# A change to a kernel

A Trainium2 kernel in Tile. Each change is traced through the code before it is run; then its result is given, and at the end why.

## The inputs

From the reference program:

~~~python
D_MODEL = 1024
BATCH = 1
SEQ = 256
DEPTH = 2
CTX_LEN = 256
GRID_W = 64
S5_WIDTH = 512
S5_GROUP = 16
S5_GROUPS = S5_WIDTH // S5_GROUP
S5_STATE = 64
DT_MIN = 1e-3
DT_MAX = 1e-1
MLA_HEADS = 8
MLA_NOPE = 64
MLA_ROPE = 32
MLA_V = 64
MLA_Q_RANK = 384
MLA_KV_RANK = 256
MLA_SCALE = (MLA_NOPE + MLA_ROPE) ** -0.5
WIN_Q_HEADS = 8
WIN_KV_HEADS = 2
WIN_GROUP = WIN_Q_HEADS // WIN_KV_HEADS
WIN_HEAD_DIM = 64
WINDOW = 128
BLOCK = 128
WIN_SCALE = WIN_HEAD_DIM ** -0.5
N_BRANCH = 3
BRANCH_WIDTH = 512
N_EXPERTS = 16
EXPERT_FF = 1024
CAPACITY_FACTOR = 2
ROPE_BASE = 10000.0
LN_EPS = 1e-6
NEG_INF = -1e30
ALPHA = (2 * DEPTH) ** 0.25
BETA = (8 * DEPTH) ** -0.25
IN_SIZES = (S5_WIDTH, MLA_Q_RANK, MLA_KV_RANK, MLA_ROPE,
            WIN_Q_HEADS * WIN_HEAD_DIM, WIN_KV_HEADS * WIN_HEAD_DIM, WIN_KV_HEADS * WIN_HEAD_DIM,
            N_BRANCH * D_MODEL)
D_IN = sum(IN_SIZES)
IN_POINTS = tuple(int(p) for p in np.cumsum(IN_SIZES)[:-1])
~~~

The reference program's inputs, by name, type and shape:

~~~text
x: float32 [1, 256, 1024]
c: float32 [1, 1024]
ctx: float32 [1, 256, 1024]
c_ctx: float32 [1024]
w_ada: float32 [2, 1024, 6144]
b_ada: float32 [2, 6144]
w_in: float32 [2, 1024, 5024]
s5_lam_re: float32 [2, 2, 32, 64]
s5_lam_im: float32 [2, 2, 32, 64]
s5_log_dt: float32 [2, 2, 32]
s5_b_re: float32 [2, 2, 32, 64, 16]
s5_b_im: float32 [2, 2, 32, 64, 16]
s5_c_re: float32 [2, 2, 32, 16, 64]
s5_c_im: float32 [2, 2, 32, 16, 64]
s5_d: float32 [2, 512]
s5_w_glu: float32 [2, 512, 512]
s5_b_glu: float32 [2, 512]
mla_q_norm: float32 [2, 384]
mla_w_uq: float32 [2, 384, 768]
mla_kv_norm: float32 [2, 256]
mla_w_ukv: float32 [2, 256, 1024]
win_sink: float32 [2, 8]
w_branch: float32 [2, 3, 512, 1024]
w_out: float32 [2, 1024, 1024]
ln1_g: float32 [2, 1024]
ln1_b: float32 [2, 1024]
ln2_g: float32 [2, 1024]
ln2_b: float32 [2, 1024]
w_router: float32 [2, 1024, 16]
w_gate: float32 [2, 16, 1024, 1024]
w_up: float32 [2, 16, 1024, 1024]
w_down: float32 [2, 16, 1024, 1024]
~~~

## The kernel

This version passes the check below. Parts that the changes do not touch are left out, as marked.

~~~python
import math
import numpy as np
import concourse.bass as bass
from concourse import mybir
F32 = mybir.dt.float32
F32R = mybir.dt.float32r
AF = mybir.ActivationFunctionType
OP = mybir.AluOpType
AX = mybir.AxisListType
PSUM = bass.MemoryType.PSUM
D = 1024
KT = 8
# ... lines 13 to 84 left out
class Arena:
# ... lines 86 to 90 left out
    def alloc(self, name, want, low=False):
# ... lines 92 to 94 left out
        while i < self.n:
            if self.stamp[i] is None:
# ... lines 97 to 99 left out
            while j < self.n and self.stamp[j] is not None:
                j += 1
            for at in range(i, j - need + 1):
                edge = (at == i) + (at + need == j)
                key = (0, -at) if low == "top" else (0, at) if low else (max(self.stamp[at:at + need]), -edge, -at)
                if best is None or key < best[0]:
                    best = (key, at)
            i = j
        if best is None:
# ... lines 109 to 127 left out
    def free(self, *names):
        self.t += 1
        for name in names:
            at, need = self.live.pop(name)
            self.stamp[at:at + need] = [self.t] * need
            self.used -= need
class Net:
# ... lines 135 to 139 left out
    def buf(self, name, cols, low=False, at=None):
        return self.A.alloc(name, cols, low) if at is None else self.A.alloc_at(name, at, cols)
    def free(self, *names):
        self.A.free(*names)
    def rot(self, name, cols, n, low=False, at=None):
        bufs = [self.buf(f"{name}#{i}", cols, low, None if at is None else at + cols * i) for i in range(n)]
        at = [0]
        def nxt():
            at[0] += 1
            return bufs[(at[0] - 1) % n]
        return nxt
    def unrot(self, **names):
        for name, n in names.items():
            self.free(*[f"{name}#{i}" for i in range(n)])
    def ps(self, tag, shape=(128, 512)):
        bufs = {"mm": 2, "F": 1, "ad": 1, "tp": 2, "sc": 2}[tag]
        self.uid += 1
        return self.psum.tile(list(shape), F32, tag=tag, bufs=bufs, name=f"{tag}{self.uid}")
    def acc4(self):
        return [self.ps(tag) for tag in ("mm", "mm", "F", "ad")]
    def fill(self, *gens):
        self.fillq += gens
    def tick(self, us):
        self.debt += us
        while self.debt > 0 and self.fillq:
# ... lines 165 to 167 left out
    def step(self):
        try:
            us = next(self.fillq[0])
            self.debt -= us
            self.ada_debt += us * self.ADA[self.l]
        except StopIteration:
            self.fillq.pop(0)
        while self.adaq and self.ada_debt > 0:
            try:
                self.ada_debt -= next(self.adaq[0])
            except StopIteration:
                self.adaq.pop(0)
    def drain(self, ada=False):
        while self.fillq:
            self.step()
        while ada and self.adaq:
            for _ in self.adaq.pop(0):
                pass
# ... lines 186 to 188 left out
    def copy(self, out, in_, eng=None):
        if eng is None:
# ... lines 191 to 205 left out
    def dump(self, name, ap):
        if self.dbg is not None and (name in self.dbg or "*" in self.dbg):
# ... lines 208 to 261 left out
        for h in range(2):
            v.scalar_tensor_tensor(y[:, hs[h]], P[h], nm, gb[:, 0, hs[h]], op0=OP.add, op1=OP.mult)
        if not again:
            v.scalar_tensor_tensor(x, y, r, gb[:, 1], op0=OP.mult, op1=OP.add)
            return
        v.scalar_tensor_tensor(x, y, r, gb[:, 1], op0=OP.mult, op1=OP.add, accum_out=nm)
        v.tensor_scalar(nm, nm, -1.0 / D, None, op0=OP.mult)
        nc.scalar.activation(y, x, AF.Square, bias=nm, accum_out=sq)
        v.tensor_scalar(sq, sq, 1.0 / D, EPS, op0=OP.mult, op1=OP.add)
        self.pow_(r2, sq, self.mhalf)
        return nm, r2
    def ln_final(self, out, x, nm, r2):
        nc = self.nc
        nb = self.small.tile([128, 1], F32, name="nbias", bufs=4)
        nc.vector.tensor_tensor(nb, nm, r2, op=OP.mult)
        nc.vector.tensor_scalar(out[:, 0:512], x[:, 0:512], nm, r2, op0=OP.add, op1=OP.mult)
        nc.scalar.activation(out[:, 512:], x[:, 512:], AF.Identity, bias=nb, scale=r2)
    def ada_start(self):
        nc = self.nc
        ct = self.small.tile([128, KT * 2], F32, name="ct", bufs=1)
        self.load(ct, self.ins["c2"])
        th = self.small.tile([128, KT * 2], F32, name="cth", bufs=1)
        nc.scalar.activation(th, ct, AF.Tanh, scale=0.5)
        nc.vector.memset(self.sc, 0.0)
        nc.vector.scalar_tensor_tensor(th, th, 1.0, ct, op0=OP.add, op1=OP.mult)
        nc.vector.tensor_scalar(self.sc.rearrange("p (k s) -> p k s", s=32)[:, :, 0:2],
                                th.rearrange("p (k s) -> p k s", s=2), 0.5, None, op0=OP.mult)
    def ada_first(self, l, own, tiles):
        nc = self.nc
        v = nc.vector
        bt, two = own[:, 512:528].rearrange("p (m k) -> p m k", m=2), own[:, 528:530]
        v.tensor_scalar(bt[:, 1], bt[:, 1], 1.0, None, op0=OP.add)
        v.tensor_reduce(two, self.c("idn").rearrange("p (j s) -> p s j", j=4)[:, 0:2], axis=AX.X, op=OP.add)
        scv = self.sc.rearrange("p (k s) -> p k s", s=32)
        for b in range(KT):
            pt = self.ps("sc")
            for r in range(2):
                for j in range(4):
                    k = 4 * r + j
                    self.mm(pt[32 * j:32 * j + 32, 0:256], scv[:, k, :], tiles[b][:, 256 * k:256 * k + 256], r == 0, r == 1)
            R = own[:, 256 * (b % 2):256 * (b % 2) + 256]
            self.copy(R, pt[:, 0:256], "v")
            for m in range(2):
                self.mm(pt[:, 256 + 2 * m:258 + 2 * m], R[:, 128 * m:128 * m + 128], two, True, True)
            v.tensor_tensor(self.modT[l % 2][:, 0:2, b], pt[:, 256:260].rearrange("p (m s) -> p m s", m=2),
# ... lines 307 to 317 stand in the diff
            ws = []
            for h in range(2):
                ws.append(self.astg())
                self.load(ws[h], src[k, :, 1024 * h:1024 * h + 1024])
            for h in range(2):
                for j in range(4):
                    i = self.mm(pt[32 * j:32 * j + 32, 256 * h:256 * h + 256], scv[:, k, :],
                                ws[h][:, 256 * j:256 * j + 256], k == 0 and h == 0, k == KT - 1)
                    if inorder or k == 0 and h + j:
                        self.tc.keep_in_program_order(i)
            yield 1.6
        nc.vector.tensor_tensor(R, pt, R, op=OP.add)
        tp = self.ps("tp")
        for b in range(4):
            self.tr(tp[:, b * 128:(b + 1) * 128], R[:, b * 128:(b + 1) * 128])
        tv = tp.rearrange("p (b jj jm s) -> p jj jm b s", b=4, jj=2, jm=2)
        for jj in range(2):
            m = 2 * g + jj
            dst = self.modT[l % 2][:, m].rearrange("p (jm b) s -> p jm b s", jm=2)
            self.nc.vector.tensor_copy(dst, tv[:, jj, :, :, 0:2])
            if m in (1, 4):
                nc.vector.tensor_scalar(self.modT[l % 2][:, m], self.modT[l % 2][:, m], 1.0, None, op0=OP.add)
        yield 0.0
    def mod_row(self, l, m, s, dst, scale=1.0):
        mt = self.modT[l % 2][:, m, :, s]
        parts = self.small.tile([128, 2, KT], F32R, name="modparts", bufs=1)
        self.put(parts, mt)
        for h in range(2):
            pt = self.ps("sc")
            for k in range(4):
                for r in range(2):
                    row = parts[:, r, 4 * h + k:4 * h + k + 1].to_broadcast([128, 128])
                    self.mm(pt[:, 128 * k:128 * k + 128], row, self.idnr, r == 0, r == 1)
            self.nc.scalar.activation(dst[:, h * 512:(h + 1) * 512], pt, AF.Copy, scale=scale)
    def split(self, hi, lo, src, pool=True):
        nc = self.nc
        nc.scalar.activation(hi, src, AF.Copy)
        self.n_sp = getattr(self, "n_sp", 0) + 1
        eng = nc.gpsimd if pool and self.n_sp % 3 == 0 else nc.vector
        eng.tensor_tensor(lo, src, hi.bitcast(F32), op=OP.subtract)
    def put(self, dst, src):
        self.nc.scalar.activation(dst[:, 0], src, AF.Copy)
        self.nc.vector.tensor_tensor(dst[:, 1], src, dst[:, 0].bitcast(F32), op=OP.subtract)
    def mm3(self, out, a, b, start, stop):
        (ah, al), (bh, bl) = a, b
# ... lines 363 to 368 left out
    def branch_parts(self, l, b, oT, q0):
# ... lines 370 to 378 left out
        self.free(f"o{b}_{l}")
        return eh, el
    def wload(self, src, a, n):
        st = self.stg()[:, :a * n].rearrange("p (a n) -> p a n", a=a)
        self.load(st, src)
        return st
    def wsplit(self, st, a, n, scale=None):
        h = a // 2
        parts = []
        for i in range(2):
            w = self.R.tile([128, 2, 512], F32R, name="wc", bufs=self.NWC)
            hi, lo = [w[:, r, :h * n].rearrange("p (a n) -> p a n", a=h) for r in range(2)]
            src = st[:, h * i:h * i + h]
            if scale is not None:
                self.n_sc = getattr(self, "n_sc", 0) + 1
                eng = self.nc.vector if self.n_sc % 2 == 0 else self.nc.gpsimd
                eng.tensor_tensor(src, src, scale[:, h * i:h * i + h], op=OP.mult)
            self.split(hi, lo, src, scale is None)
            parts += [(hi[:, k], lo[:, k]) for k in range(h)]
        def get(k, c=slice(None)):
            return parts[k][0][:, c], parts[k][1][:, c]
        return get
    def wchunk(self, src, a, n):
        return self.wsplit(self.wload(src, a, n), a, n)
    def modulated_split(self, l, x, in_place, step, stats):
        nc = self.nc
        mt = self.modT[l % 2]
        xns = {}
        for t in range(4):
            xns[t] = x[t] if in_place[t] else self.buf(f"xn{t}", D)
            if t in stats:
                self.ln_final(xns[t], x[t], *stats[t])
            else:
                self.ln_apply(xns[t], x[t], "va"[t % 2])
        step(None, None)
        hh, hl = [self.block(f"h{r}", F32R).rearrange("p (k n) -> p k n", k=KT) for r in range(2)]
        part = lambda k, c: (hh[:, k, c], hl[:, k, c])
        tmps = self.rot("htmp", 512, 3)
        units = [(k, s) for k in range(KT) for s in range(2)] if l == 0 else [(k, s) for s in range(2) for k in range(KT)]
        for u in range(0, 16, 2):
            (k, s), (k1, s1) = units[u:u + 2]
            next(self.first, None)
            if s1 and k1 > 2 and k1 % 2:
                step(part, (k1 - 3) // 2)
            tp, h = self.ps("tp"), tmps()
            for i, (k, s) in enumerate(units[u:u + 2]):
                for t in range(2):
                    self.tr(tp[:, 256 * i + 128 * t:256 * i + 128 * t + 128], xns[2 * s + t][:, k * 128:(k + 1) * 128])
            for i, (k, s) in enumerate(units[u:u + 2]):
                c = slice(256 * i, 256 * i + 256)
                scale, shift = mt[:, 1, k, s:s + 1], mt[:, 0, k, s:s + 1]
                nc.scalar.activation(hh[:, k, 256 * s:256 * s + 256], tp[:, c], AF.Identity, bias=shift, scale=scale)
                nc.vector.tensor_scalar(h[:, c], tp[:, c], scale, shift, op0=OP.mult, op1=OP.add)
            if s != units[u][1]:
                hi, lo = hh[:, k], hl[:, k]
            else:
                c = slice(256 * s, 256 * s + 256)
                h = h.rearrange("p (k n) -> p k n", k=2)
# ... lines 437 to 443 stand in the diff
    def s5_setup(self, l, S, NP):
        nc = self.nc
        v, g = nc.vector, nc.gpsimd
        S["rho"] = rho = self.small.tile([128, 32], F32, name="s5rho", bufs=1)
        S["fr"] = self.small.tile([128, 32], F32, name="s5fr", bufs=1)
        big = max(23 * 32, 256 * (NP + 1), 1024)
        ws, wt, used = self.buf("s5ws", big), self.buf("s5wt", 320 * NP + 1152), [0]
        def part(n):
            used[0] += n
            return wt[:, used[0] - n:used[0]]
        prm = part(96).rearrange("p (a n) -> p a n", a=3)
        self.load(prm, self.ins["s5_prm"][l])
        dsk = part(16)[:, 0:4]
        self.load(dsk, self.ins["s5_dk"][l])
        cb = [part(64 * NP).rearrange("p (r d j h) -> p r d j h", r=2, d=2, j=NP),
              part(64 * NP).rearrange("p (r d j h) -> p r d j h", r=2, d=2, j=NP)]
        def load_part(j0):
            for t, n in zip(cb, ("s5_b", "s5_c")):
                for r_ in range(2):
                    self.load(t[:, r_], self.ins[n][l].rearrange("p (r d j h) -> p r d j h", r=2, d=2, j=16)
                              [:, r_, :, j0:j0 + NP])
        n = [0]
        W = ws[:, 0:23 * 32]
        def t32():
            n[0] += 1
            return W[:, 32 * (n[0] - 1):32 * n[0]]
        lr, li, ld = prm[:, 0], prm[:, 1], prm[:, 2]
        keep = [lambda i: i]
        tt = lambda o, a, b, op: keep[0](v.tensor_tensor(o, a, b, op=op))
        gt = lambda o, a, b, op: keep[0](g.tensor_tensor(o, a, b, op=op))
        dt, x, mag, th, kk, r = t32(), t32(), t32(), t32(), t32(), t32()
        g.tensor_tensor(dt, self.econst.to_broadcast([128, 32]), ld, op=OP.pow)
        tt(x, lr, dt, OP.mult)
        g.tensor_tensor(mag, self.econst.to_broadcast([128, 32]), x, op=OP.pow)
        tt(th, li, dt, OP.mult)
        v.tensor_scalar(kk, th, 1.0 / TWO_PI, MAGIC, op0=OP.mult, op1=OP.add)
        v.tensor_scalar(kk, kk, MAGIC, None, op0=OP.subtract)
        v.scalar_tensor_tensor(r, kk, -C1, th, op0=OP.mult, op1=OP.add)
        v.scalar_tensor_tensor(r, kk, -C2, r, op0=OP.mult, op1=OP.add)
        v.scalar_tensor_tensor(r, kk, -C3, r, op0=OP.mult, op1=OP.add)
        v.tensor_scalar(r, r, 3.1415925, -3.1415925, op0=OP.min, op1=OP.max)
        sn, sh = t32(), t32()
        nc.scalar.activation(sn, r, AF.Sin)
        nc.scalar.activation(sh, r, AF.Sin, scale=0.5)
        cm1, ai, cmag, am1, ar = t32(), t32(), t32(), t32(), t32()
# ... lines 489 to 527 left out
        yield
# ... lines 529 to 545 left out
        kp = self.ps("sc")
        kpv = kp.rearrange("p (q d c) -> p q d c", q=4, d=2)
        CEf = [t.rearrange("p d j e h -> p d j (e h)") for t in CE]
        for j0 in range(0, 16, NP):
# ... lines 550 to 565 left out
            for d in range(2):
# ... lines 567 to 589 left out
                yield
# ... lines 591 to 605 left out
            yield
            BZ = ws[:, 0:128 * NP].rearrange("p (r d j c) -> p r d j c", r=2, d=2, j=NP)
            g.memset(BZ, 0.0)
            for g2 in range(2):
                rows = slice(64 * g2, 64 * g2 + 64)
                for r_ in range(2):
                    self.copy(BZ[rows, r_, :, :, 16 * g2:16 * g2 + 16], BB[rows, r_], "v" if r_ else "a")
# ... lines 613 to 620 left out
            yield
# ... lines 622 to 632 left out
        mps = [self.ps("sc") for _ in range(2)]
        for x_ in range(2):
            for s in range(4):
                for jp in range(2):
                    rows = slice(64 * jp, 64 * jp + 64)
                    mpv = mps[jp].rearrange("p (x q c) -> p x q c", x=2, q=4)
                    lo = (3 - s) * 16
                    self.mm(mpv[:, x_], sel[rows, s, x_, :], KXf[rows, :, lo:lo + 64], s == 0, s == 3)
        for jp in range(2):
            self.copy(MM[jp].rearrange("p x q c -> p (x q c)"), mps[jp])
        self.free("s5ws", "s5wt")
        self.dump(f"s5rho{l}", rho)
        yield
    def s5_product(self, l):
        src = lambda kc: self.w_in(l, 0, 512)[:, 2 * kc:2 * kc + 2]
        chunk = lambda kc: self.wsplit(self.early.pop(0) if self.early else self.wload(src(kc), 2, 512), 2, 512)
# ... lines 649 to 662 left out
    def s5_inputs(self, l, pts):
# ... lines 664 to 677 left out
        self.free("s5X")
        return U
    def s5_main(self, l, U, S, tick, full):
# ... lines 681 to 701 left out
        def turns(*bufs):
            at = [0]
            def nxt():
                at[0] += 1
                return bufs[(at[0] - 1) % len(bufs)]
            return nxt
# ... lines 708 to 716 left out
        angs = turns(*[part(516) for _ in range(1 if full else 2)])
# ... lines 718 to 733 left out
        def head(m):
            Z = Zb[m % NB]
            TC, TS = tabs[m]
            for d in range(2):
                V = self.ps("sc").rearrange("p (a r c) -> p a r c", a=2, r=2)
                us = slice(0, 128) if d == 0 else slice(64, 192)
                for r_ in range(2):
                    for (a, g2) in ((0, 0), (1, 1), (1, 0), (0, 1)):
                        rows = hi_ if g2 else lo_
                        self.mm(V[rows, a, r_], BM[r_][d][rows, 2 * m + a], U[rows, m, a, us], True, True)
# ... lines 744 to 771 left out
        def tail(m):
            St = Sb[m % NB]
            Yt = Ys()[:, :2 * NC].rearrange("p (a c) -> p a c", a=2)
            yv = [self.ps("mm") for _ in range(2)]
            jp, q = m % 2, m // 2
            def step(n, a, g2):
                rows = hi_ if g2 else lo_
                if n == 0:
                    self.mm(yv[a][rows, 0:NC], MM[jp][rows, a, q], U[rows, m, a, 128 - NC:128], True, False)
                else:
                    d, r_ = divmod(n - 1, 2)
                    e0 = 16 if d == 0 else 0
                    self.mm(yv[a][rows, 0:NC], CEf[r_][rows, d, 2 * m + a, e0:e0 + 64], St[rows, a, d, r_],
# ... lines 785 to 810 left out
        self.free("s5U", *parts)
        return Y
    def s5_glu(self, l, Y, full):
# ... lines 814 to 823 left out
        for f in range(4):
# ... lines 825 to 837 left out
            self.free("ga", "gy")
        self.free("s5Y")
        oT = self.buf(f"o0_{l}", 2048, low=True).rearrange("p (f n) -> p f n", f=4)
        for f in range(4):
            pt = self.ps("mm")
            for k in range(4):
                self.mm(pt[:, :N], wg[:, k, f * 128:(f + 1) * 128], G[:, k], k == 0, k == 3)
            tg = self.buf("gt", N)
            nc.scalar.activation(tg, pt[:, :N], AF.Tanh, scale=0.25, bias=bgl[:, f:f + 1])
# ... lines 847 to 849 left out
            self.free("gt")
        self.free("s5G", "wglu")
# ... lines 852 to 855 left out
    def proj_tok(self, l, h, full):
# ... lines 857 to 859 left out
        for Z, n in ((ZB, 416), (ZA, 384)):
            pts = self.acc4()
            for kc in range(4):
                ks = slice(2 * kc, 2 * kc + 2)
                st = self.stg()[:, :2 * n].rearrange("p (a n) -> p a n", a=2)
# ... lines 865 to 878 left out
    def rms(self, Z, tts, nf):
        nc = self.nc
        for t in tts:
# ... lines 882 to 885 left out
            self.free("sq")
# ... lines 887 to 903 left out
    def softmax(self, sc, P, scale, sink=None):
        nc = self.nc
        v = nc.vector
        na = int(sc.shape[1])
        st = self.small.tile([128, 8], F32, name="smst", bufs=6)
        mx, sm, ri = st[:, 0:na], st[:, 2:2 + na], st[:, 4:4 + na]
        if sink is None:
            v.tensor_reduce(mx, sc, axis=AX.X, op=OP.max)
            v.tensor_scalar(mx, mx, -scale, None, op0=OP.mult)
        else:
            v.tensor_reduce(mx, sc, axis=AX.X, op=OP.max)
# ... lines 915 to 919 left out
        for a in range(na):
            nc.scalar.activation(P[:, a], sc[:, a], AF.Exp, scale=scale, bias=mx[:, a:a + 1],
                                 accum_out=sm[:, a:a + 1])
        if sink is not None:
# ... lines 924 to 954 left out
    def mla_branch(self, l, Z, full, tick, early):
# ... lines 956 to 988 left out
        self.free("krsw")
# ... lines 990 to 997 left out
        for t in range(4):
            V[t] = self.buf(f"V{t}", 512, True)
            pt = self.ps("mm")
            for k in range(2):
                self.mm3(pt, at(kvT, k, slice(t * 128, t * 128 + 128)), w(k), k == 0, k == 1)
            self.copy(V[t], pt)
        self.free("KR", *[f"ZA{t}" for t in Z[0]], *[f"ZB{t}" for t in Z[1]])
        oT = self.buf(f"o1_{l}", 2048, low=True).rearrange("p (f n) -> p f n", f=4)
        self.softmax_buffers(full)
        tmps = self.rot("qat", 256, 2, True)
        for hp in range(4):
            st = self.stg().rearrange("p (a n) -> p a n", a=8)
# ... lines 1010 to 1028 left out
            for a in range(2):
                P = self.pl().rearrange("p (a n) -> p a n", a=2)
                for qt in range(2):
                    qc = 256 - q0 + qt * 128
                    sc = self.ps("sc")
                    self.mm3(sc[:, 0:256], two(QB[a], slice(qc, qc + 128)), two(KH[a], slice(0, 256)), True, True)
                    self.mm3(sc[:, 256:512], two(QA[a], slice(qt * 128, qt * 128 + 128)), two(KH[a], slice(256, 512)),
                             True, True)
                    self.softmax(sc[:, None, :], P[:, qt:qt + 1], MLA_SCALE)
# ... lines 1038 to 1041 left out
            if full:
                for a in range(2):
                    sc = self.ps("sc").rearrange("p (a n) -> p a n", a=2)
                    for qt in range(2):
                        self.mm3(sc[:, qt], two(QB[a], slice(qt * 128, qt * 128 + 128)), two(KH[a], slice(0, 256)),
                                 True, True)
                    P = self.pc().rearrange("p (a n) -> p a n", a=2)
                    self.softmax(sc, P, MLA_SCALE)
# ... lines 1050 to 1055 left out
        self.unrot(qat=2)
        self.free(*[f"V{t}" for t in range(4)])
# ... lines 1058 to 1060 left out
    def softmax_buffers(self, full):
        self.pl, self.ptl = self.rot("Pl", 1024, 3, True), self.rot("PTl", 1024, 2, True)
        if full:
            self.pc, self.ptc = self.rot("Pc", 512, 2, True), self.rot("PTc", 512, 2, True)
    def softmax_buffers_free(self, full):
        self.unrot(Pl=3, PTl=2)
        if full:
            self.unrot(Pc=2, PTc=2)
    def win_proj(self, l, h, full):
# ... lines 1070 to 1076 left out
        rows = [slice(0, 64), slice(64, 128)]
        def put_heads(dst, src):
            for a in range(2):
                nc.scalar.activation(dst[rows[a], a], src[rows[a]], AF.Copy)
                v.tensor_tensor(dst[rows[1 - a], a], src[rows[a]], dst[rows[a], a].bitcast(F32), op=OP.subtract)
        kf = self.buf("wkf", 512)
        def rope(dst, src, two=True):
            pp = self.ps("sc")
            for r in rows:
# ... lines 1086 to 1093 left out
            self.free("wr1", "wr2")
        pt = self.ps("F")
        w = self.wchunk(self.w_in(l, 1696, 1824), KT, 128)
        for k in range(KT):
            self.mm3(pt, w(k), h(k, slice(0, 512)), k == 0, k == KT - 1)
        kp = self.buf("wkp", 512)
        self.copy(kp, pt, "a")
# ... lines 1101 to 1108 left out
        for f in range(4):
            pt = self.ps("mm" if f % 2 == 0 else "F")
            w = self.wchunk(self.w_in(l, 1184 + f * 128, 1312 + f * 128), KT, 128)
            for k in range(KT):
                self.mm3(pt[:, q0:], w(k), h(k, slice(q0, 512)), k == 0, k == KT - 1)
            put_heads(QP[:, f], pt[:, q0:])
            self.copy(kp[:, 0:256], pt[:, 256:], "a")
            rope(QR[:, f], kp[:, 0:256])
        self.free("wkf", "wkp")
        return QP, QR, KW
    def win_branch(self, l, Z, QP, QR, KW, full, tick):
# ... lines 1120 to 1124 left out
        rows = [slice(0, 64), slice(64, 128)]
        def score(out, q, k, a, qc, kc, stop):
            self.mm(out, q[rows[a], a, qc], k[rows[a], 1 - a, kc], True, False)
            self.mm(out, q[:, a, qc], k[:, a, kc], False, stop)
        pv = lambda t: t.rearrange("p (a n) -> p a n", a=2)
        for hp in range(4):
            kv = hp // 2
            vals = [[Z[1][t][:, 288 + 64 * kv:352 + 64 * kv] for t in range(4)]] * 2
            Ps = [pv(self.pl()) for _ in range(2)]
            for qt in range(2):
# ... lines 1135 to 1137 left out
                sc = [self.ps("sc"), self.ps("sc")]
                for a in range(2):
                    score(sc[a][:, 0:256], QP[:, hp], KW[:, kv], a, qc, slice(0, 256), True)
                for a in range(2):
                    score(sc[a][:, 256:512], QR[:, hp], KW[:, kv], a, qs, slice(256, 512), False)
                for a in range(2):
                    self.mm(sc[a][:, off:off + 128], *((self.maskr, self.idnr) if qt else (self.idnr, self.maskr)), False, True)
                for a in range(2):
                    self.softmax(sc[a][:, None, :], Ps[a][:, qt:qt + 1], WIN_SCALE, sk[:, 2 * hp + a:2 * hp + a + 1])
# ... lines 1147 to 1149 left out
            if full:
                sc = [self.ps("sc").rearrange("p (a n) -> p a n", a=2) for _ in range(2)]
                for qt in range(2):
                    for a in range(2):
                        score(sc[a][:, qt], QP[:, hp], KW[:, kv], a, slice(qt * 128, qt * 128 + 128), slice(0, 256), True)
                for a in range(2):
                    Pc.append(pv(self.pc()))
                    self.softmax(sc[a], Pc[a], WIN_SCALE, sk[:, 2 * hp + a:2 * hp + a + 1])
# ... lines 1158 to 1171 left out
    def branch(self, l, b, d2, o, q0, use, tags="FF"):
# ... lines 1173 to 1175 left out
        for _ in range(self.FEED_BRANCH[l]):
            self.feed()
        for i in range(2):
# ... lines 1179 to 1183 left out
            yield 2.6 * (512 - q0) / 512
    def gates(self, l, h, b, TG, q0):
        for dt in range(KT):
            self.gate(l, h, b, dt, TG[:, dt], q0)
            yield 5.1 * (512 - q0) / 512
    def branches(self, l, b, o, mT, q0):
        def use(dt, pp):
            self.nc.vector.scalar_tensor_tensor(mT[:, dt], mT[:, dt], 1.0, pp, op0=OP.add, op1=OP.mult)
        for d2 in range(4):
            yield from self.branch(l, b, d2, o, q0, use)
    def gated(self, l, h, b, o, mT, q0, scale, tag="FF", TG=None, tags="FF"):
# ... lines 1195 to 1202 left out
        for d2 in range(4):
            for dt in (2 * d2, 2 * d2 + 1):
                if TG is None:
                    tgs[dt] = self.tgs()
                    self.gate(l, h, b, dt, tgs[dt], q0, tag[dt % 2])
                    yield 5.1 * (512 - q0) / 512
                else:
                    tgs[dt] = TG[:, dt]
            yield from self.branch(l, b, d2, o, q0, use, tags)
# ... lines 1212 to 1216 left out
    def out_proj(self, l, m, s, q0, m2, x):
        mh, ml = m
        wsrc = self.ins["w_out"][l].rearrange("(k p) n -> p k n", p=128)
        pts = [self.ps(tag) for tag in (("mm", "mm", "tp", "tp") if s else ("sc", "sc", "F", "ad"))]
# ... lines 1221 to 1224 left out
        for k in range(KT):
            w = self.wload(wsrc[:, k].rearrange("p (a n) -> p a n", a=2), 2, 512)
            for _ in range(self.FEED_OUT[l][k]):
# ... lines 1228 to 1235 left out
    def out_norm(self, l, pts, x, s, gb):
        st = self.norm
        for i in range(2):
            t = 2 * s + i
            st[t] = self.ln_affine(pts[2 * i:2 * i + 2], x[t], self.xn[t], gb, True, "va"[i])
            self.dump(f"x1_{l}_{t}", x[t])
# ... lines 1242 to 1252 left out
    def expert_ring(self, l):
# ... lines 1254 to 1270 left out
        def issue(n, behind=False):
            for _ in range(min(n, len(ready), 192 - at[0])):
# ... lines 1273 to 1275 left out
                name, ap = tiles[at[0]] = ready.pop(0)
# ... lines 1277 to 1280 left out
        def weight(i):
            while at[1] < i:
                name, ap = tiles.pop(at[1])
# ... lines 1284 to 1286 left out
                elif name in self.A.live:
                    self.free(name)
# ... lines 1289 to 1293 left out
    def router(self, l, wr, streams):
        v = self.nc.vector
        mt = self.modT[l % 2]
        pt = self.ps("sc")
# ... lines 1298 to 1303 left out
        for k in range(KT):
            self.mm(pt[:, 0:32 * ns], self.ones1.to_broadcast([128, 128]), rw[:, k].rearrange("p s a e -> p (s a e)"),
                    k == 0, k == KT - 1)
        row = self.buf("rrow", 64, True, self.T["rrow"])
        v.tensor_copy(row[:, 0:32 * ns], pt[:, 0:32 * ns])
        for n, s in enumerate(streams):
            self.rrow[s] = row[:, 32 * n:32 * n + 32].rearrange("p (a e) -> p a e", a=2)
    def scores(self, l, s, x, n, AFF, tags):
# ... lines 1312 to 1316 left out
        hts = self.rot("mht", 512, 2, at=self.T["mht"])
# ... lines 1318 to 1328 left out
        self.unrot(mht=2)
# ... lines 1330 to 1347 left out
        self.free("rls")
    def choose(self, l, AFF, NS):
# ... lines 1350 to 1378 left out
        self.free("raff", "rtk", "rrow", "rw")
# ... lines 1380 to 1385 left out
    def gather(self, l, xn, XS, g, ks=range(KT)):
# ... lines 1387 to 1389 left out
        for k in ks:
            pt = self.ps("F" if k % 2 else "ad")
            for n, s in streams:
                for i in range(2):
                    t = 2 * s + i
                    self.mm(pt[:, 128 * n:128 * n + 128], xn[t][:, k * 128:(k + 1) * 128],
                            self.OH[t].rearrange("p e c -> p (e c)"), i == 0, i == 1)
            for n, s in streams:
                src = pt[:, 128 * n:128 * n + 128].rearrange("p (e c) -> p e c", c=32)
# ... lines 1399 to 1404 left out
    def moe(self, l, x, xn, full, weight, XS, nxt):
# ... lines 1406 to 1410 left out
        M = 32 * NS
# ... lines 1412 to 1414 left out
        for e in range(16):
            xe = XS[e // 4 % 2][:, :, e % 4]
            gu = [self.ps("sc"), self.ps("sc")]
# ... lines 1418 to 1429 left out
            if e == 8:
                self.free(*[f"{n}{t}" for t in tts for n in ("mxn", "oh")])
                self.OH = {}
                if nxt is not None:
                    self.S = {}
                    self.setup = self.s5_setup(nxt, self.S, 4)
            elif e > 8 and nxt is not None:
                for _ in range(3):
                    next(self.setup, None)
            if e == 0:
                weight(8)
                m5, eth, eht = [self.buf(k, NF, at=self.T[k]) for k in ("m5", "eth", "eht")]
                pt = self.ps("mm")
                for c in range(CT):
                    for i in range(NS):
                        rows = slice(M * c + 32 * i, M * c + 32 * i + 32)
                        for k in range(NF // 128):
                            row = self.modT[l % 2][:, 5, c * (NF // 128) + k, i + 2 - NS:i + 3 - NS].to_broadcast([128, 32])
                            self.mm(pt[rows, 128 * k:128 * k + 128], row, self.c("idn"), True, True)
                self.copy(m5, pt[:, :NF], "a")
# ... lines 1450 to 1475 left out
            if e % 4 == 3:
# ... lines 1477 to 1480 left out
                for n in range(NS):
# ... lines 1482 to 1488 left out
                    scat = lambda pt, i, h, start: self.mm(pt, CM[:, i * 128:(i + 1) * 128], YS[n][:, halves[h]], start, True)
# ... lines 1490 to 1493 left out
                    if e < 15:
                        for i, t in enumerate(two):
                            for h, hs in enumerate(halves):
                                pt = self.ps(("F", "ad")[h])
                                scat(pt, i, h, True)
                                v.tensor_tensor(x[t][:, hs], x[t][:, hs], pt, op=OP.add)
                        continue
                    for i, t in enumerate(two):
                        pts[t] = [self.ps(tag) for tag in (("F", "ad"), ("sc", "sc"), ("tp", "tp"), ("mm", "mm"))[2 * n + i]]
# ... lines 1503 to 1509 left out
        self.free("m5", "rwt", "cm", *[f"ys{n}" for n in range(NS)], "eth", "eht", "slots")
        return pts
    def finish(self, l, x, pts, again):
        gb = self.ln_rows(l, 2)
        for t in pts:
            y = self.buf(f"yt{t}", D)
            self.stats[t] = self.ln_affine(pts[t], x[t], y, gb, again, "va"[t % 2])
            self.free(f"yt{t}")
            self.dump(f"x2_{l}_{t}", x[t])
        self.free("lngb")
    def build(self, layers=(0, 1), stop=None):
        tc, nc = self.tc, self.nc
        self.dbg_out = {}
        self.fillq, self.adaq, self.debt, self.ada_debt = [], [], 0.0, 0.0
        with tc.tile_pool(name="main", bufs=1) as main, \
                tc.tile_pool(name="small", bufs=1) as small, \
                tc.tile_pool(name="ps", bufs=1, space=PSUM) as psum:
            self.small, self.psum, self.main = small, psum, main
            self.sc = main.tile([128, KT * 32], F32, name="silu_c")
# ... lines 1529 to 1541 left out
            self.adarow = [self.buf(f"ada{i}", 512, low=True) for i in range(2)]
# ... lines 1543 to 1547 left out
            next(self.setup)
            self.stg = self.rot("stg", 1024, 4, True)
            own = self.buf("adafirst", 532)
            self.load(own[:, 512:528].rearrange("p (m k) -> p m k", m=2), self.ins["b_t"])
            for t in range(4):
                self.load(x[t], self.xin(t))
            tiles = []
            for i in range(3):
                big = self.block(f"big{i}", F32)
                tiles += [big[:, c:c + 2048] for c in range(0, int(big.shape[1]), 2048)]
            tiles += [self.block(f"extra{i}", F32)[:, 0:2048] for i in range(2)] + [late[:, 0:2048]]
            for k in range(KT):
                self.load(tiles[k], self.ins["w_ada"][layers[0], 0, k])
                if k in (1, 3):
                    kc = len(self.early)
                    self.early.append(self.wload(self.w_in(layers[0], 0, 512)[:, 2 * kc:2 * kc + 2], 2, 512))
            self.first = self.ada_first(layers[0], own, tiles)
            for l in layers:
                self.layer(l, x, 1 if l == 0 and 1 in layers else None)
            for t in (2, 3):
                self.load(self.out[0, (t - 2) * 128:(t - 1) * 128], x[t])
    def take_late(self, n):
        late = self.late = self.buf("late", 4096, at=self.LATE)
        bufs = [late[:, i:i + 1024] for i in range(4096 - 1024 * n, 4096, 1024)]
        if n < 4:
            self.adarow = [late[:, 0:512], late[:, 512:1024]]
        at = [0]
        def nxt():
            at[0] += 1
            return bufs[(at[0] - 1) % n]
        self.astg = nxt
        return late
    def xin(self, t):
        return self.ins["ctx" if t < 2 else "x"][0, (t % 2) * 128:(t % 2) * 128 + 128]
    def layer(self, l, x, nxt):
        tc, nc = self.tc, self.nc
        full = l == 0
        self.l = l
        q0 = 0 if full else 256
        N = 512 - q0
        with tc.tile_pool(name=f"parts{l}", bufs=1, reuse_waits="tile") as self.R:
            if l:
                self.stg = self.rot("stg", 1024, 3, at=20288)
            step, pts = self.s5_product(l)
            if full:
                self.load(self.const[:, 128:], self.ins["const"][:, 128:])
                self.load(self.buf("round", 192), self.ins["round"])
            h = self.modulated_split(l, x, [full or t < 2 for t in range(4)], step, self.stats)
            self.free(*[f"x{t}" for t in range(4 if full else 2)])
            if full:
                nc.scalar.activation(self.round[:, 0:128], self.c("idn"), AF.Copy)
                nc.scalar.activation(self.round[:, 128:], self.A.at("round", 192), AF.Copy)
                self.free("round")
            U = self.s5_inputs(l, pts)
            for _ in self.setup:
                pass
            S = self.S
            Z = self.proj_tok(l, h, full)
# ... lines 1606 to 1612 stand in the diff
                tg2 = self.buf("tg2", KT * N, True).rearrange("p (k n) -> p k n", k=KT)
                self.fill(self.gates(l, h, 2, tg2, q0))
            Y = self.s5_main(l, U, S, 4.2 if full else 4.1, full)
            o0 = self.s5_glu(l, Y, full)
            self.drain()
            QP, QR, KW = self.win_proj(l, h, full)
            o0 = self.branch_parts(l, 0, o0, q0)
            if not full:
                weight, grow, self.feed = self.expert_ring(l)
                grow(blocks=[(self.block("big2", F32), 192), (self.block("extra1", F32)[:, 0:2048], 192)])
            self.fill(self.branches(l, 0, o0, mT, q0))
            self.tgs = self.rot("tg", N, 3, True)
            early = self.mla_early(l, Z, full)
            o2 = self.win_branch(l, Z, QP, QR, KW, full, 5.2 if full else 2)
            self.drain()
            o2 = self.branch_parts(l, 2, o2, q0)
            self.fill(self.gated(l, h, 2, o2, mT, q0, 0.25, TG=None if full else tg2))
            if not full:
                tg1 = self.buf("tg1", KT * N, True).rearrange("p (k n) -> p k n", k=KT)
                self.fill(self.gates(l, h, 1, tg1, q0))
            o1 = self.mla_branch(l, Z, full, 13 if full else 6.5, early)
            self.drain()
            o1 = self.branch_parts(l, 1, o1, q0)
            T = self.T = self.PLACES[l]
            if full:
                weight, grow, self.feed = self.expert_ring(l)
                grow(*T["E"], blocks=[(self.block(f"big{i}", F32), 100) for i in range(3)], hold=True)
            else:
                self.free("tg2")
                grow(T["E0"], blocks=[(self.block(f"h{r}", F32), 192) for r in range(2)])
                grow(T["E1"], blocks=[(self.block("big1", F32), 192)], hold=True)
                grow(*T["E2"], hold=True)
            self.fill(self.gated(l, h, 1, o1, mT, q0, 1.0, ("mm", "F"), TG=None if full else tg1,
                                 tags=("sc", "sc") if full else ("F", "mm")))
            self.drain(True)
            self.dump(f"modT{l}", self.modT[l % 2].rearrange("p m k s -> p (m k s)"))
            self.unrot(tg=3)
            if full:
                self.free("ada0", "ada1")
            else:
                self.free("tg1")
            if full:
                for t in range(4):
                    x[t] = self.buf(f"x{t}", D, at=D * ((t + 2) % 4))
                    self.load(x[t], self.xin(t))
# ... lines 1658 to 1662 left out
            self.free("mT", "late")
# ... lines 1664 to 1679 left out
            self.free("wr")
# ... lines 1681 to 1683 left out
            self.unrot(stg=4 if full else 3)
            if full:
                grow(*T["F1"], blocks=[(self.block(f"extra{r}", F32)[:, 0:2048], 160) for r in range(2)])
                grow(blocks=[(self.block(f"h{r}", F32), 192) for r in range(2)])
            else:
                grow(*T["F1"], blocks=[(self.block("extra0", F32)[:, 0:2048], 192), (self.block("big0", F32), 192)])
            self.feed = lambda: None
        with tc.tile_pool(name=f"late{l}", bufs=1, reuse_waits="tile") as pool:
            NS = 2 if full else 1
            xs = pool.tile([128, 2048 * NS], F32, name="xs")
            XS = xs.rearrange("p (g k e c) -> p g k e c", g=2, k=KT, e=4)
            XS = [XS[:, g] for g in range(2)]
            grow(blocks=[] if full else [(pool.tile([128, 2048], F32, name="more"), 192)],
                 single=[xs[:, 2048:]] if full else [])
            self.free(*[f"m2{s}" for s in m2])
            grow(*T["F2"])
            AFF = self.buf("raff", 64 * NS, at=T["raff"]).rearrange("p (t s e) -> p t s e", t=2, s=NS)
            nc.gpsimd.memset(AFF, 0.0)
            for s in ((1, 0) if full else (1,)):
                self.out_norm(l, pts[s], x, s, gb)
                if s == 2 - NS:
                    self.free("lngb")
                    grow(*T["F3"])
                tags = ("sc", "sc", "F", "ad") if NS == 1 or not s else ("tp", "tp")
                self.scores(l, s, x, s + NS - 2, AFF, tags)
            self.free(*[f"x{t}" for t in tts])
            grow(*T["F4"])
            self.choose(l, AFF, NS)
            grow(*T["F5"])
            pts = self.moe(l, x, self.xn, full, weight, XS, nxt)
            self.T = {}
            tts = (0, 1, 2, 3) if full else (2, 3)
            self.free(*[n for n in self.A.live if n[0] in "EF"])
            self.take_late(3)
            self.finish(l, x, pts, nxt is not None)
    ARENA_COLS = 27456
    LATE = 23360
    BLOCKS = dict(h0=4096, h1=4096, big0=4096, big1=4096, big2=2048, extra0=2064, extra1=2064)
    PLACES = [dict(E=((21312, 172), (19264, 172), (17152, 160)), E3=((15104, 160),), raff=9216, wr=9344, rls=9472, rw=9600,
                   rrow=10112, slots=10240, mxn=(10496, 11520, 12544, 13568), oh=14592, lngb1=23360, m2=25408, mht=8192,
                   eth=23360, eht=23872, m5=24384, rwt=24896, cm=25152, ys=25408,
                   F1=((4096, 192), (6144, 192)), F2=(), F3=(), F4=((0, 0), (2048, 0)), F5=((8192, 192),)),
              dict(E0=(7168, 192), E1=(13312, 192), E2=((15360, 192), (9216, 192), (11264, 192)),
                   E3=((2048, 192), (5120, 192)),
                   raff=19200, wr=18944, rls=19072, rw=19264, rrow=19520, slots=18688, mxn=(17408, 4096), oh=18432,
                   lngb1=23360, m2=24384, mht=20288, eth=23360, eht=23616, m5=23872, rwt=24128, ys=24384, cm=18944,
# ... lines 1730 to 1735 stand in the diff
    f = lambda n: np.ascontiguousarray(np.asarray(inputs[n]))
    a = {}
    for n in ("x", "ctx", "w_in", "s5_w_glu", "win_sink", "w_branch", "w_out", "ln1_g", "ln1_b",
              "ln2_g", "ln2_b", "w_router"):
        a[n] = f(n)
    for n in ("w_gate", "w_up", "w_down"):
        a[n] = f(n).reshape(DEPTH, N_EXP, 4, 2, 128, D).swapaxes(3, 4).reshape(DEPTH, N_EXP, 4, 128, 2 * D)
    c, cc = f("c").reshape(D), f("c_ctx").reshape(D)
    a["c2"] = np.stack([cc.reshape(KT, 128), c.reshape(KT, 128)], -1).transpose(1, 0, 2).reshape(128, KT * 2)
    a["w_ada"] = f("w_ada").reshape(DEPTH, KT, 128, 3, 4, 2, 256).transpose(0, 3, 1, 2, 5, 4, 6).reshape(DEPTH, 3, KT, 128, 2048).copy()
    a["w_ada"][0, 0] = f("w_ada")[0].reshape(KT, 128, 6, KT, 128)[:, :, 0:2].transpose(3, 1, 0, 2, 4).reshape(KT, 128, 2048)
    a["b_t"] = f("b_ada")[0].reshape(6, KT, 128)[0:2].transpose(2, 0, 1)
    b = f("b_ada").reshape(DEPTH, 3, 4, 1, 512)
    a["b_rep"] = np.broadcast_to(b, (DEPTH, 3, 4, 32, 512)).reshape(DEPTH, 3, 128, 512)
    def states(t):
        t = t.reshape(DEPTH, 2, 16, 2, 64)
        return t.transpose(0, 3, 4, 1, 2).reshape(DEPTH, 128, 32)
    ld = np.broadcast_to(f("s5_log_dt")[..., None], (DEPTH, 2, 32, 64))
    a["s5_prm"] = np.stack([states(f("s5_lam_re")), states(f("s5_lam_im")), states(ld)], 2)
    def rows(re, im):
        t = np.stack([re, im], 1).reshape(DEPTH, 2, 2, 16, 2, 64, 16)
        return t.transpose(0, 4, 5, 1, 2, 3, 6).reshape(DEPTH, 128, 2, 2, 16, 16)
    a["s5_b"] = rows(f("s5_b_re"), f("s5_b_im")).reshape(DEPTH, 128, 1024)
    a["s5_c"] = rows(f("s5_c_re").swapaxes(-1, -2), f("s5_c_im").swapaxes(-1, -2)).reshape(DEPTH, 128, 1024)
    a["s5_dk"] = f("s5_d").reshape(DEPTH, 4, 128).transpose(0, 2, 1)
    a["s5_bg"] = f("s5_b_glu").reshape(DEPTH, 4, 128).transpose(0, 2, 1)
    qn = f("mla_q_norm").reshape(DEPTH, 3, 128)
    kn = f("mla_kv_norm").reshape(DEPTH, 2, 128)
    a["mla_gain"] = np.concatenate([qn, kn], 1).transpose(0, 2, 1)
    uq = f("mla_w_uq").reshape(DEPTH, 384, 8, 96)
    nope, rope = uq[..., :64], np.concatenate([uq[..., 64:96], uq[..., 80:96], uq[..., 64:80]], -1)
    odd = (np.arange(8) % 2 == 1)[:, None]
    a["w_uqx"] = np.concatenate([np.where(odd, rope, nope), np.where(odd, nope, rope)], -1).reshape(DEPTH, 384, 1024)
    kv = f("mla_w_ukv").reshape(DEPTH, 256, 8, 2, 64)
    a["w_ukvp"] = kv.transpose(0, 1, 3, 2, 4).reshape(DEPTH, 256, 1024)
    a["const"] = _CONST
    a["round"] = _ROUND[0]
    a["sel"] = _SEL[0]
    return {k: np.ascontiguousarray(v) for k, v in a.items()}
def _program(arrays, dbg=None, layers=(0, 1), **tckw):
    tckw.setdefault("schedule_with_timeline_sim", True)
    import concourse.bacc as bacc
    import concourse.tile as tile
    nc = bacc.Bacc("TRN2", target_bir_lowering=False, num_devices=1, dynamic_dma_scratch_size=64)
# ... lines 1780 to 1786 left out
def kernel(**inputs):
    from concourse.bass_utils import run_bass_kernel_spmd
    arrays = _prepare(inputs)
    nc, _ = _program(arrays)
    r = run_bass_kernel_spmd(nc, [{"in_" + n: v for n, v in arrays.items()}], core_ids=[0])
    return r.results[0]["out_0"]
~~~

## The check

Each version is built for the chip and then run in the instruction-level simulator with its race detector on. The run must end, and the outputs must be finite and agree with the reference within bounds. A version can fail by a data race, a semaphore race, a deadlock, NaN or inf, wrong values, a read of memory that it has not written, or a refusal by the build. The simulator fills memory that was never written with NaN and refuses most reads of bytes that still belong to an earlier tile. Tile gives a tile its slot at its first write; tiles of one tag take their slots in the order in which the code first writes them, while other ready work may be reordered; a deadlock over slots is found when the kernel is built. The race detector takes semaphore waits and drains, with what follows from them, as order. Queue order serves between TensorE's matmuls and transposes, except in the row-tile case below; on another engine it does not order a compute instruction's write after an earlier compute instruction's read, whatever the distance. It also counts as data races, when nothing orders them, two engines on one PSUM bank and 32-partition quadrant, reads included; two matmuls from different row tiles of one tiling mode into one bank and quadrant; and two Pool instructions in which different Q7 cores both read or both write the same 16 partitions, the cores being counted from each operand's start partition. A wait on an engine's compute instruction covers its earlier compute instructions. Most reads of SBUF or PSUM bytes last written under another tensor's name are refused, padding included.

## Change 1, to the kernel above

~~~diff
--- before.py
+++ after.py
@@ -307,11 +307,27 @@
                             bt[:, :, b, None].to_broadcast([128, 2, 2]), op=OP.add)
             yield
         self.free("adafirst")
-    def ada_group(self, l, g, inorder=False):
-        nc = self.nc
-        R = self.adarow[(l + g) % 2]
+    def ada_behind(self, l):
+        stg = self.astg
+        self.astg = self.rot("ast", 1024, 10)
+        rows = [self.buf(f"adar{i}", 512) for i in range(2)]
+        gens = [self.ada_group(l, g, True, "sc", rows[g - 1]) for g in (1, 2)]
+        for n in self.BEHIND:
+            for _ in range(n):
+                while gens and next(gens[0], None) is None:
+                    gens.pop(0)
+            yield
+        for g in gens:
+            for _ in g:
+                pass
+        self.unrot(ast=10)
+        self.free("adar0", "adar1")
+        self.astg = stg
+    def ada_group(self, l, g, inorder=False, tag="ad", R=None):
+        nc = self.nc
+        R = self.adarow[(l + g) % 2] if R is None else R
         self.load(R, self.ins["b_rep"][l, g])
-        pt = self.ps("ad")
+        pt = self.ps(tag)
         scv = self.sc.rearrange("p (k s) -> p k s", s=32)
         src = self.ins["w_ada"][l, g]
         for k in range(KT):
@@ -437,7 +453,8 @@
                 hi, lo = hh[:, k - 1:k + 1, c], hl[:, k - 1:k + 1, c]
             (nc.gpsimd if u % 4 else nc.vector).tensor_tensor(lo, h, hi.bitcast(F32), op=OP.subtract)
         step(part, 3)
-        next(self.first, None)
+        for _ in self.first:
+            pass
         self.unrot(htmp=3)
         self.free(*[f"xn{t}" for t in range(4) if not in_place[t]])
         return part
@@ -1606,7 +1623,7 @@
             if full:
                 self.adaq += [self.ada_group(l, 1), self.ada_group(l, 2)]
             if nxt is not None:
-                self.adaq += [self.ada_group(nxt, g) for g in range(3)]
+                self.adaq += [self.ada_group(nxt, 0)]
             mT = self.buf("mT", KT * N, True, 12416 if full else None).rearrange("p (k n) -> p k n", k=KT)
             self.fill(self.gates(l, h, 0, mT, q0))
             if not full:
@@ -1730,6 +1747,7 @@
                    F1=((21312, 192),), F2=((25408, 192),), F3=(), F4=((0, 0),), F5=((19264, 192),))]
     NWC = 4
     ADA = [1.0, 0.4]
+    BEHIND = (0, 0, 2, 3, 3, 3, 3, 2)
     FEED_OUT = [[0, 1] * 4, [0, 1] * 4]
     FEED_BRANCH = [0, 1]
 def _prepare(inputs):
~~~

### Trace

1. The diff, hunk by hunk.
 - Hunk 1 adds the generator `ada_behind(l)`. It uses a ring `ast` of ten 1024-column buffers, rows `adar0` and `adar1`, and `ada_group` for g = 1 and 2 with PSUM tag "sc". `ada_group` gains `tag="ad"` and `R=None`; the defaults give the old tag and the old `self.adarow[(l + g) % 2]`.
 - Hunk 2, at the end of `modulated_split`, replaces one `next(self.first, None)` with a loop that exhausts `self.first`.
 - Hunk 3 makes `self.adaq` receive `ada_group(nxt, 0)` instead of groups 0, 1 and 2 of the next layer.
 - Hunk 4 adds `BEHIND = (0, 0, 2, 3, 3, 3, 3, 2)`.

2. `ada_group` with default arguments. `self.ada_group(l, 1)` gives tag "ad" and R None, so `R = self.adarow[(l + g) % 2] if R is None else R` picks the same buffer as before. For the queue that remains, (0,1), (0,2), (1,0), the row indices are 1, 0, 1. The generators run one after another (`self.adaq[0]` until StopIteration), so row 1 is loaded again only after its earlier group has been traced, and Tile orders the reload behind the reader. In each group the eight matmuls per k write column tiles 32j in two 256-column halves of one bank, as before. This closes.

3. The drain of `self.first` at layer 0. `ada_first` yields once per b, eight times. The loop `for u in range(0, 16, 2)` runs eight trips, with one `next(self.first, None)` each, so b = 0 is traced at u = 0, b = 3 at u = 6 and b = 7 at u = 14. The old ninth `next` resumed after the last yield, ran `self.free("adafirst")` and ended. The new `for _ in self.first` does the same: no further yield, one free, end. At layer 1 the generator is already exhausted, unless something assigns a new one to `self.first`, and the loop does nothing. The hunk is harmless as it stands.

4. Who runs `ada_behind`? The body of a generator runs only when it is called and advanced. The diff calls it nowhere. The printed assignment is `self.first = self.ada_first(layers[0], own, tiles)` in `build`, before `for l in layers`. The start of `layer` is printed from `tc, nc = self.tc, self.nc` to `Z = self.proj_tok(l, h, full)`, and it assigns no `self.first`. The lines left out are untouched by the diff. The hunk offsets agree with this: +16 after the first hunk, +17 after the second, and 1606 to 1623 and 1730 to 1747 thereafter. An untouched line that calls `self.ada_behind` on the executed path would have raised an error in the passing version, which has no such method in the replaced region. `ada_behind` is therefore dead code, and so is `BEHIND`. Its count can still be checked: 2+3+3+3+3+2 = 16, against two groups of nine yields each, with the rest left to its final loop. Its ring and PSUM uses never reach the program.

5. Which parts of `modT[1]` are still written? A group g writes `m = 2 * g + jj`, jj = 0 and 1:
 - group 0 writes m = 0, 1;
 - group 1 writes m = 2, 3;
 - group 2 writes m = 4, 5.
 At layer 0, `ada_first` writes m = 0, 1 of `modT[0]`, and `adaq` has (0,1) and (0,2), which give m = 2 to 5. For nxt = 1 the queue has only (1,0), giving m = 0, 1 of `modT[1]`. At layer 1, `full` is False and `nxt` is None, so neither append runs. The closing `self.drain(True)` finds nothing for groups 1 and 2. So m = 2, 3, 4, 5 of `modT[1]`, 16 columns each, lose their only printed writer.

6. Could `modT[1]` share storage with layer 0's values? The index is `self.modT[l % 2]`: 0 for layer 0 and 1 for layer 1. Both are needed at once, since (1,0) is queued during layer 0 while `modT[0][:, 5]` is still read by layer 0's MoE, so they are separate. The allocation is in lines left out, and whether it includes a fill is not visible. No printed line fills it, and the passing code had no need of a fill because six m slices per layer were written.

7. Are those slices read at layer 1? The printed `moe` at e == 0 does `row = self.modT[l % 2][:, 5, c * (NF // 128) + k, i + 2 - NS:i + 3 - NS].to_broadcast([128, 32])`. With l = 1, NS = 1, i = 0, it takes column s = 1 of m = 5 and feeds it to `self.mm(pt[rows, ...], row, self.c("idn"), True, True)`. The result goes to `m5`. `router` also takes `mt = self.modT[l % 2]`, in lines partly left out, and `mod_row` reads `self.modT[l % 2][:, m, :, s]` for its caller's m. At least the m = 5 read is certain and comes before the output loads in `build`. No branch skips it.

8. What does that read meet? `modT[1]` has a slot from the first write by (1,0), so Tile can place the tile and has no cycle to find. Bytes of m = 2 to 5 have no writer. They are memory never written, which the simulator fills with NaN. If the slot lay over bytes of an earlier tile, the read would be refused as well. NaN in a matmul operand would also spread through the products with the identity, since NaN times 0 is NaN. So the fault is a read of unwritten memory, and its visible sign may be reported as NaN.

9. Other effects of the removal. With fewer ada groups there are fewer "ad" tiles and staging loads. First-write order within tag "ad" stays the code's order. `ada0` and `ada1` are freed under `if full` after `drain(True)`, when the queue is empty. No new pair of unordered accesses, no new semaphore use and no new space results.

10. Weighing. The first and certain fault, on every schedule, is that groups 1 and 2 of layer 1 are taken off the queue and their replacement generator is never started. The forecast is a failing run in layer 1 on the read of `modT[1]` slices that nobody wrote. The second reading of the same event is NaN on the way, and finite wrong values are left only if an unseen line fills the tile.

Verdict before the run: it reads memory that it has not written, or goes out of bounds (chance of passing: 3 in 100).

### Result

The version read memory that it had not written, or went out of bounds.

~~~text
RuntimeError: Attempt to read data for sbuf tensor modT1_66 (id: 8) accessed memory that's uninitialized
~~~

## Trying a fix

Steps 4 to 8 found it: `modT1_66` is likely `modT[1]`, whose slices m = 2 to 5 lost their writer when hunk 3 dropped groups 1 and 2. The repair starts `ada_behind(l)` as layer 1's `self.first`, which `modulated_split` already advances and exhausts.

~~~diff
--- before.py
+++ after.py
@@ -1606,4 +1606,5 @@
             if l:
                 self.stg = self.rot("stg", 1024, 3, at=20288)
+                self.first = self.ada_behind(l)
             step, pts = self.s5_product(l)
             if full:
~~~

Eight `next` calls meet the eight entries of `BEHIND`, and hunk 2's loop finishes both groups before m = 2 to 5 are needed. Tag "sc" stays clear of `acc4`. The main risk is arena space: ring and rows take 11264 columns, and 27456 less late, `stg`, x, xn and `htmp` leaves 12608. Left-out buffers, or later fixed places that shifted allocations now cover, could still break the build, though a fit is likelier. Chance of passing: 77 in 100.

The patched version passed the check.

The pass confirms that starting `ada_behind(l)` supplies the missing writes and that its 11264 columns fit; the patched version was not run on a chip. The patch cures the fault, adds no order beyond the generator's own and gives up no part of the change. By the code, creating it as `self.ada_behind(nxt)` beside `self.setup` in `moe` would also do, since its body starts only at the first `next`; that was not run. Hunk 2's loop was not tested alone. That `modT1_66` is `modT[1]` rests on a left-out allocation.

## Why change 1 failed

The rule is the check's own: memory must be written before it is read. Before the change, `self.adaq += [self.ada_group(nxt, g) for g in range(3)]` kept it, because `self.drain(True)` in layer 0 ran every group to its end before layer 1 began. A chip would be harmed too (not run): by the code, m = 5 feeds `m5` through a matmul, so leftover bytes would enter the result.

The trace in hindsight. The forecast was right, and by the true cause. Steps 4 and 5 decided it and hold: one found `ada_behind` never called, the other listed the slices left without a writer. Step 6 rested on a left-out allocation. Its argument for separate storage was thin, since group (1,0) writes only m = 0 and 1, but the tile's name in the message supports it, and the refusal shows that no fill had covered the bytes read. Step 8's doubt between a refused read and NaN is settled for the refused read. Which line read first stays open, because the message does not name it; a left-out line before `moe` is likely.

To carry over. When a change moves work out of a queue into a new Python generator, find the line that creates it and the line that runs it to its end, then list which slices of the shared tile each remaining producer writes against those later read.
